# A change to a kernel

A Trainium2 kernel in raw Bass. Each change is traced through the code before it is run; then its result is given, and at the end why.

## The inputs

From the reference program:

~~~python
D_MODEL = 1024
BATCH = 1
SEQ = 1024
DEPTH = 1
DEC_BATCH = 1
DEC_SEQ = 64
PAST_LEN = 2048
CHUNK = 64
D_MIX = D_MODEL
POOL_WIDTH = D_MIX // 2
POOL_WINDOWS = (2, 4, 8, 16)
N_POOL_GROUPS = len(POOL_WINDOWS)
POOL_GROUP_W = POOL_WIDTH // N_POOL_GROUPS
POOL_HIST = max(POOL_WINDOWS) - 1
HEAD_DIM = 64
N_HEADS = (D_MIX - POOL_WIDTH) // HEAD_DIM
N_KV_HEADS = 2
GQ = N_HEADS // N_KV_HEADS
ATTN_WIDTH = N_HEADS * HEAD_DIM
KV_WIDTH = N_KV_HEADS * HEAD_DIM
IN_WIDTH = POOL_WIDTH + ATTN_WIDTH + 2 * KV_WIDTH
WINDOW = 128
PREV_CHUNKS = WINDOW // CHUNK
N_EXPERTS = 64
TOP_K = 6
N_EXPERT_GROUPS = 8
TOPK_GROUPS = 4
D_EXPERT = 256
D_SHARED = 256
ROUTED_SCALE = 2.5
EXPERT_BLOCK = 128
NORM_EPS = 1e-6
kernel_name = 'streaming_pool_swa_sink_moe'
_drawn_inputs = setup_inputs
def setup_inputs(seed: int = 0) -> dict:
    key = jax.random.key(seed)
    ks = jax.random.split(key, 24)
    def nrm(k, shape, scale):
        return jax.random.normal(k, shape, jnp.float32) * scale
    kv_rows = min(WINDOW, PAST_LEN)
    return {
        'x_prompt': nrm(ks[0], (BATCH, SEQ, D_MODEL), 1.0),
        'x_sample': nrm(ks[1], (DEC_BATCH, DEC_SEQ, D_MODEL), 1.0),
        'c_prompt': nrm(ks[2], (BATCH, D_MODEL), 1.0),
        'c_sample': nrm(ks[3], (DEC_BATCH, D_MODEL), 1.0),
        'state_pool': nrm(ks[4], (DEPTH, DEC_BATCH, POOL_HIST, POOL_WIDTH), 1.0),
        'cache_k': nrm(ks[5], (DEPTH, DEC_BATCH, kv_rows, N_KV_HEADS, HEAD_DIM), 1.0),
        'cache_v': nrm(ks[6], (DEPTH, DEC_BATCH, kv_rows, N_KV_HEADS, HEAD_DIM), 1.0),
        'w_ada': nrm(ks[7], (DEPTH, D_MODEL, 6 * D_MODEL), 0.5 * D_MODEL ** -0.5),
        'b_ada': nrm(ks[8], (DEPTH, 6 * D_MODEL), 0.02),
        'norm_gains': 1.0 + nrm(ks[9], (DEPTH, 4, D_MODEL), 0.05),
        'w_in': nrm(ks[10], (DEPTH, D_MODEL, IN_WIDTH), D_MODEL ** -0.5),
        'w_pool': nrm(ks[11], (DEPTH, N_POOL_GROUPS, POOL_GROUP_W, POOL_GROUP_W), POOL_GROUP_W ** -0.5),
        'pool_scale': 1.0 + nrm(ks[12], (DEPTH, POOL_WIDTH), 0.05),
        'attn_sinks': nrm(ks[13], (DEPTH, N_HEADS), 0.5),
        'w_out': nrm(ks[14], (DEPTH, D_MIX, D_MODEL), D_MIX ** -0.5),
        'w_router': nrm(ks[15], (DEPTH, D_MODEL, N_EXPERTS), D_MODEL ** -0.5),
        'router_bias': nrm(ks[16], (DEPTH, N_EXPERTS), 0.01),
        'w_gate': nrm(ks[17], (DEPTH, N_EXPERTS, D_MODEL, D_EXPERT), D_MODEL ** -0.5),
        'w_up': nrm(ks[18], (DEPTH, N_EXPERTS, D_MODEL, D_EXPERT), D_MODEL ** -0.5),
        'w_down': nrm(ks[19], (DEPTH, N_EXPERTS, D_EXPERT, D_MODEL), D_EXPERT ** -0.5),
        'ws_gate': nrm(ks[20], (DEPTH, D_MODEL, D_SHARED), D_MODEL ** -0.5),
        'ws_up': nrm(ks[21], (DEPTH, D_MODEL, D_SHARED), D_MODEL ** -0.5),
        'ws_down': nrm(ks[22], (DEPTH, D_SHARED, D_MODEL), D_SHARED ** -0.5),
    }
def setup_inputs(seed=0):
    import zlib
    import numpy as np
    out = dict(_drawn_inputs(seed))
    spreads = {}
    factors = {'attn_sinks': 8.0}
    for name, (base, spread) in spreads.items():
        noise = np.random.default_rng([zlib.crc32(name.encode()), seed]).standard_normal(out[name].shape)
        drawn = base * np.exp(spread * noise) if base else spread * noise
        out[name] = __import__('jax').numpy.asarray(drawn.astype(out[name].dtype))
    for name, factor in factors.items():
        out[name] = (out[name] * factor).astype(out[name].dtype)
    return out
~~~

## The kernel

This version passes the check below. Parts that the changes do not touch are left out, as marked.

~~~python
from contextlib import ExitStack
import concourse.bass as bass
from concourse import mybir
F32 = mybir.dt.float32
F32R = mybir.dt.float32r
BF16 = mybir.dt.bfloat16
I32 = mybir.dt.int32
U32 = mybir.dt.uint32
ALU = mybir.AluOpType
ACT = mybir.ActivationFunctionType
AX = mybir.AxisListType
P = 128
D = 1024
KD = D // P
SEQ, DEC = 1024, 64
N = SEQ + DEC
NT = -(-N // P)
ROWS = [min(P, N - P * t) for t in range(NT)]
CHUNK = 64
PW = 512
WINDOWS = (2, 4, 8, 16)
NG = len(WINDOWS)
HIST = max(WINDOWS) - 1
HD = 64
NJ = 4
KV = 128
WIN = 128
INW = PW + 512 + 2 * KV
NE, TOPK, EG, TOPG = 64, 6, 8, 4
DE = 256
KF = DE // P
SCALE_R = 2.5
EPS = 1e-6
MAX_TILES = -(-(N * TOPK + NE * P) // P)
GROUPS, GROUP = 7, 8
AHEAD = 3
assert NE - 1 + GROUPS * GROUP >= MAX_TILES and GROUP % 2 == 0 and NE % 2 == 0
TAB = NE + GROUPS * GROUP + AHEAD
RING = 4
HIS = 2
SBUF_AT = 16512
PIECES = 4
WSLOT = KD * 2 * DE + KF * D
UL = HIST + SEQ + HIST + DEC
US = HIST + SEQ
KL = SEQ + WIN + DEC
BLOCKS = [(0, 512), (512, 512), (1024, DEC)]
CHUNKS = [(0, 0, 64, "v", -1), (64, 0, 128, "v", 0)]
# ... lines 49 to 51 left out
def build(nc, x_prompt, x_sample, c_prompt, c_sample, state_pool, cache_k, cache_v, w_ada, b_ada,
# ... lines 53 to 55 left out
    with ExitStack() as ctx:
        def sb(name, shape, dt=F32):
            return ctx.enter_context(nc.sbuf_tensor(name, shape, dt))
        def sem(name):
            return ctx.enter_context(nc.semaphore(name))
        h2_rows = nc.dram_tensor("h2_rows", (N, D), F32, kind="Internal").ap()
        x1_rows = nc.dram_tensor("x1_rows", (N, D), F32, kind="Internal").ap()
        y_acc = nc.dram_tensor("y_acc", (N + P, D), F32, kind="Internal").ap()
        BIG, TR, XS, RW = RING * WSLOT, KD * N, NT * D, 4 * 2 * D
# ... lines 65 to 69 left out
        def f32r_at(name, where, n):
            return nc.alloc_sbuf_tensor_at(name, [P, n], F32R, offset=SBUF_AT + 4 * where)
# ... lines 72 to 74 left out
        MAT = KD * DE
# ... lines 76 to 80 left out
        mods = sb("mods", [P, 2 * KD, 2])
        a1 = sb("a1", [P, KD, 2])
# ... lines 83 to 113 left out
        hT = tr[:, :].rearrange("p (k n) -> p k n", k=KD)
        def tr_at(at, n):
            return tr[:, at:at + n]
# ... lines 117 to 121 left out
        def f32r_tiles(name, where, k):
            return f32r_at(name, where, k * P)[:, :].rearrange("p (k n) -> p k n", k=k)
        xTh, xTl = f32r_tiles("xTh", BIG + 6 * D, KD), f32r_tiles("xTl", BIG + 7 * D, KD)
        aTh, aTl = f32r_tiles("aTh", BIG + 8 * D, KF), f32r_tiles("aTl", BIG + 5 * D + 2 * DE, KF)
        def at(a, n):
            return big[:, a:a + n]
# ... lines 128 to 150 left out
        def g_buf(n):
            at_g[0] += n
            assert at_g[0] <= WSLOT - 2 * D
            return at(at_g[0] - n, n)
# ... lines 155 to 157 left out
        def x1_t(t):
            return at(WSLOT + D * t, D)
        def y_t(t):
            return at((3 * WSLOT + D * t) % BIG, D)
        def xf(t):
            return xs[:, WSLOT + D * (t % 3):WSLOT + D * (t % 3 + 1)]
# ... lines 164 to 168 left out
        def s_buf(n):
            at_s[0] += n
            assert at_s[0] <= NT * D
            return xs[:, at_s[0] - n:at_s[0]]
# ... lines 173 to 188 left out
        def h_buf(n):
            at_h[0] += n
            assert at_h[0] <= 3 * 2 * D
            return hb[:, at_h[0] - n:at_h[0]]
# ... lines 193 to 200 left out
        def small_g(n, k=NT):
            return g_buf(n * k).rearrange("p (t n) -> p t n", t=k)
# ... lines 203 to 208 left out
        ps = ctx.enter_context(nc.psum_tensor("ps", [P, 8, 512], F32))
        def bank(b):
            return ps[:, b, :]
        def pair(b):
            return ps[:, b:b + 2, :].rearrange("p b n -> p (b n)")
        const_pool = sem("const_pool")
# ... lines 215 to 228 left out
        ada_mm = sem("ada_mm")
        mods_s = sem("mods_s")
        row_mm = sem("row_mm")
        row_s = sem("row_s")
        dchain = sem("dchain")
        achain = sem("achain")
        pchain = sem("pchain")
        ss_s = sem("ss_s")
        ms_s = sem("ms_s")
        sq_s = sem("sq_s")
        rstd_s = sem("rstd_s")
        xn_s = sem("xn_s")
        ht_mm = sem("ht_mm")
        ht_s = sem("ht_s")
        misc_mm = sem("misc_mm")
        misc_ev = sem("misc_ev")
        uz_s = sem("uz_s")
        proj_mm = sem("proj_mm")
        ev_s = sem("ev_s")
        outs_mm = sem("outs_mm")
        outs_ev = sem("outs_ev")
        stored = sem("stored")
        outs_st = sem("outs_st")
        pool_st = sem("pool_st")
# ... lines 253 to 265 left out
        pv_mm = sem("pv_mm")
        o_s = sem("o_s")
# ... lines 268 to 297 left out
        shy_st = [sem(f"shy_st{b}") for b in range(2)]
# ... lines 299 to 325 left out
        added = sem("added")
# ... lines 327 to 332 left out
        def chained(eng, s):
            n = [0]
            def link(ins):
                n[0] += 1
                ins.then_inc(s, 1)
                eng.wait_ge(s, n[0])
            return link
        def rows_of(prompt, sample, t):
            return prompt[0, P * t:P * (t + 1), :] if t < SEQ // P else sample[0, :, :]
# ... lines 342 to 349 left out
        N_U = len(groups)
        for g in range(3):
            groups.append(("v", g, 0, 0))
        N_V = len(groups)
# ... lines 354 to 356 left out
        N_PROJ = len(groups)
# ... lines 358 to 360 left out
        VECS = [(2, 0, 1), (3, 2, None), (4, 1, 2), (5, 3, 3)]
        LAST_U = N_V + 10
        ROWS_AT = [6, N_U, N_V + 3, N_V + 9]
        def evac_group(eng, n, kind, c, a, n_):
            src = bank(n % 4)
            def copy(out, in_):
                return eng.activation(out, in_, ACT.Copy)
            if kind == "v":
                if c < 2:
                    return copy(vt[:, 4 * c:4 * c + 4, :], src.rearrange("p (t n) -> p t n", t=4))
                return copy(vt[0:DEC, 9, :], src[0:DEC, 0:KV])
            if kind == "pool":
                out, sc = hT[:, c, a:a + n_], colv[:, 96 + c:97 + c]
                return eng.activation(out, src[:, 0:n_], ACT.Copy, scale=sc)
            if c < NG:
                to = HIST + a if a < SEQ else US + HIST
                return copy(u[:, c, to:to + n_], src[:, 0:n_])
            if c < 8:
                return copy(q[:, c - 4, a:a + n_], src[:, 0:n_])
            to = a if a < SEQ else SEQ + WIN
            return copy(kT[:, to:to + n_], src[:, 0:n_])
        NCH = len(CHUNKS)
        def raw_of(e, m):
            return raw[m][:, bass.ds(((e + 1) & (RING - 1)) * WSLOT, MAT)]
        def lo_of(e, m, n=1):
            return lor[:, bass.ds(((e + 1) & (RING - 1)) * WSLOT + m * MAT, n * MAT)]
        def hi_of(e, m, n=1):
            if m == 2:
                return hi_dn[:, bass.ds((e & (HIS - 1)) * WSLOT, MAT)]
            return hi_gu[:, bass.ds((e & (HIS - 1)) * WSLOT + m * MAT, n * MAT)]
        def split_rest(eng, e, m):
            return eng.tensor_tensor(lo_of(e, m), raw_of(e, m), hi_of(e, m).bitcast(F32), ALU.subtract)
        def raw_at(m, s):
            return raw[m][:, s * WSLOT:s * WSLOT + MAT]
        def sh_raw(m):
            return raw_at(m, 3)
        def sh_lo(m):
            return lor[:, 3 * WSLOT + m * MAT:3 * WSLOT + (m + 1) * MAT]
        def sh_hi(m):
            return hi_dn[:, 0:MAT] if m == 2 else hi_gu[:, m * MAT:(m + 1) * MAT]
        def tiles(eng, tile, last):
            with eng.Fori(0, NE // 2 - 1) as p:
                tile(p * 2 + 1, 1)
                tile(p * 2 + 2, 0)
            with eng.Fori(0, GROUPS) as g:
                with eng.If(g * GROUP + (NE - 1) <= last):
                    with eng.Fori(0, GROUP // 2) as p:
                        for odd in (1, 0):
                            i = g * GROUP + p * 2 + (NE - odd)
                            with eng.If(i <= last):
                                tile(i, odd)
        def last_tile(eng, last, step):
            for odd in range(2):
                with eng.If((last & 1) == odd):
                    step(last, odd)
        block = ctx.enter_context(nc.Block())
        @block.sync
        def _(sp):
# ... lines 419 to 431 left out
            for t in range(6, NT):
                sp.wait_ge(ht_mm, t - 5)
                sp.dma_start(xb[t - 6][0:ROWS[t], :], rows_of(x_prompt, x_sample, t)).then_inc(x_in[t], 16)
            sp.dma_start(wpool, w_pool[0].rearrange("g c d -> c g d")).then_inc(wpool_s, 16)
# ... lines 436 to 452 left out
            sp.wait_ge(proj_mm, N_PROJ)
            sp.dma_start(wo[:, 0:NG, :], w_out[0, 0:PW].rearrange("(k p) n -> p k n", p=P)).then_inc(w_out_s, 16)
            for h in range(2):
                src = w_out[0, PW + 256 * h:PW + 256 * (h + 1)].rearrange("(j d) n -> d j n", d=HD)
                sp.dma_start(wo[64 * h:64 * h + 64, NG:NG + NJ, :], src).then_inc(w_out_s, 16)
            def load_gate_up(g, s):
                for m, v in enumerate((gate_v, up_v)):
                    src = v.rearrange("(g s) p n -> s g p n", s=RING)[s, bass.ds(g, 1)].rearrange("a p n -> (a p) n")
                    sp.dma_start(raw_at(m, (s + 1) % RING), src).then_inc(gu_slot[s], 16)
            def load_down(g, s):
                src = down_v.rearrange("(g s) p k n -> s g p k n", s=RING)[s, bass.ds(g, 1)].rearrange("a p k n -> (a p) k n")
                sp.dma_start(raw_at(2, (s + 1) % RING).rearrange("p (k n) -> p k n", k=KF), src).then_inc(dn_slot[s], 16)
            def load_expert(g, s):
                load_gate_up(g, s)
                load_down(g, s)
            sp.wait_ge(pv_mm, NCH)
            sp.wait_ge(outs_st, 64)
            for t in range(3):
# ... lines 471 to 491 left out
            for t in range(NT):
                sp.wait_ge(shy_s, t + 1)
                sp.dma_start(y_acc[P * t:P * t + ROWS[t], :], shy[t % 2][0:ROWS[t], :]).then_inc(shy_st[t % 2], 16)
                if t in (4, 5):
                    sp.wait_ge(gu_slot[t - 4], 32)
# ... lines 497 to 499 left out
            for b in range(2):
                sp.wait_ge(shy_st[b], 16 * ((NT + 1 - b) // 2))
            sp.wait_ge(shd_mm, NT)
            sp.wait_ge(tables, 1)
# ... lines 504 to 536 left out
            last = sp.value_load(lasti[0:1, NE - 1:NE], min_val=NE - 1, max_val=MAX_TILES - 1)
            sp.wait_ge(added, 16 * (last + 3))
            for t in range(NT):
                sp.dma_start(y_t(t)[0:ROWS[t], :], y_acc[P * t:P * t + ROWS[t], :]).then_inc(y_in[t], 16)
# ... lines 541 to 546 left out
        def _(pool):
            link = chained(pool, pchain)
            pool.dma_start(sink[0:64, :], attn_sinks[0:1, 0:NJ].to_broadcast([64, NJ])).then_inc(misc_in, 16)
            pool.dma_start(sink[64:128, :], attn_sinks[0:1, NJ:2 * NJ].to_broadcast([64, NJ])).then_inc(misc_in, 16)
            pool.dma_start(rbias[:, :], router_bias[0:1, :].to_broadcast([P, NE])).then_inc(misc_in, 16)
            pool.dma_start(wrt[:, :, :].rearrange("p k n -> p (k n)"), w_router[0].rearrange("(p k) n -> p (k n)", k=KD)).then_inc(misc_in, 16)
# ... lines 553 to 556 left out
            for r in (0, P // 2):
                pool.dma_start(y_acc[N + r:N + r + P // 2, :], x_prompt[0, r:r + P // 2, :]).then_inc(added, 16)
            link(pool.memset(ident[:, :], 0.0))
            pool.affine_select(out=ident[:, :], in_=ident[:, :], compare_op=ALU.not_equal, fill=1.0, base=0,
# ... lines 561 to 586 left out
            for n, (qc, _, _, _, _) in enumerate(CHUNKS):
                if n >= 2:
                    pool.wait_ge(sc_mm, n - 1)
                for h in range(2):
                    r = slice(64 * h, 64 * h + 64)
                    pool.tensor_copy(qbd[n % 2][r, :, r], q[r, :, qc:qc + CHUNK]).then_inc(qbd_s, 1)
                    pool.wait_ge(qbd_s, 2 * n + h + 1)
            def rest(out, of, hi):
                return pool.tensor_tensor(out, of, hi.bitcast(F32), ALU.subtract)
            def sh_x(t):
                r = slice(0, ROWS[t])
                pool.wait_ge(xh_s, t + 1)
                rest(Xl[t % 2][:, :, r], hT[:, :, P * t:P * t + ROWS[t]], Xh[t % 2][:, :, r]).then_inc(xl_s, 1)
            for t in range(NT):
                r, c = slice(0, ROWS[t]), t // (SEQ // P)
# ... lines 602 to 616 left out
            def sh_act(t):
                r = slice(0, ROWS[t])
                pool.wait_ge(ath_s, t + 1)
                rest(aTsl[:, :, r], actTs[:, :, r], aTsh[:, :, r]).then_inc(sht_s, 1)
# ... lines 621 to 627 left out
                    pool.wait_ge(sht_mm, t)
                pool.tensor_tensor(acts[r, :], sgs[r, :], ups[r, :], ALU.mult).then_inc(sha_s, 1)
                if t + 2 < NT:
                    sh_x(t + 2)
            pool.wait_ge(xl_s, NT)
            for b in range(2):
                ins = pool.memset(xg[b], 0.0)
            ins.then_inc(uz_s, 1)
            sh_act(NT - 1)
            for b in range(2):
                pool.wait_ge(shy_st[b], 16 * ((NT + 1 - b) // 2))
            pool.wait_ge(added, 32)
            gather_bound, add_bound = pool.to_reg(N - 1), pool.to_reg(N + P - 1)
            def gather(i, b):
                pool.wait_ge(idx_s, i + 1)
                pool.sem_inc(pool_turn, 1)
                pool.indirect_dma_start(out=xg[b], out_offset=None, in_=h2_rows,
                                        in_offset=bass.IndirectOffsetOnAxis(ap=idxg[b][:, 0:1], axis=0),
                                        bounds_check=gather_bound, oob_is_err=False).then_inc(gathered[b], 16)
            def scatter_add(i, b):
                pool.wait_ge(added, 16 * (i + 2))
                pool.wait_ge(yw_s, i + 2)
                pool.sem_inc(pool_turn, 1)
                pool.indirect_dma_start(out=y_acc, out_offset=bass.IndirectOffsetOnAxis(ap=idxs[b][:, 0:1], axis=0),
                                        in_=yw[b], in_offset=None, bounds_check=add_bound,
                                        compute_op=ALU.add).then_inc(added, 16)
            def down_rest(e):
                pool.wait_ge(round_d, e + 1)
                split_rest(pool, e, 2).then_inc(lo_d, 1)
            pool.wait_ge(uz_s, 3)
            gather(0, 0)
            gather(1, 1)
            pool.wait_ge(xt_mm, 1)
            gather(2, 0)
            down_rest(0)
            pool.wait_ge(xt_mm, 2)
            gather(3, 1)
            pool.wait_ge(tables, 1)
            last = pool.value_load(lasti[0:1, NE - 1:NE], min_val=NE - 1, max_val=MAX_TILES - 1)
            def tile(i, odd):
                f = pool.value_load(ftab[0:1, bass.ds(i, 1)], min_val=0, max_val=2)
                e = pool.value_load(etab[0:1, bass.ds(i, 1)], min_val=0, max_val=NE - 1)
                with pool.If(f > 0):
                    down_rest(e)
                pool.wait_ge(xt_mm, i + 2)
                gather(i + AHEAD, 1 - odd)
                scatter_add(i - 1, 1 - odd)
# ... lines 675 to 677 left out
                r = slice(0, ROWS[t])
                pool.wait_ge(fin_g, t + 1)
                pool.tensor_tensor(x1_t(t)[r, :], x1_t(t)[r, :], y_t(t)[r, :], ALU.add).then_inc(fin_s[0], 1)
        @block.scalar
        def _(act):
            link = chained(act, achain)
            act.wait_ge(colv_s, 1)
            act.activation(sil[:, :, :].rearrange("p k c -> p c k"), colv[:, 80:96].rearrange("p (c k) -> p c k", c=2),
                           ACT.Silu).then_inc(sil_s, 1)
            act.wait_ge(ms_s, 1)
            for g in range(3):
                three = range(3 * g, 3 * g + 3)
                for t in three:
                    r = slice(0, ROWS[t])
                    act.wait_ge(x_in[t], 16)
                    ins = act.activation(pair(4)[r, :], xb[t % 6][r, :], ACT.Square, accum_out=ss[r, t:t + 1])
                    if t < 3 * g + 2:
                        link(ins)
                    else:
                        ins.then_inc(ss_s, 1)
                act.wait_ge(ms_s, g + 2)
                act.activation(rstd[:, 3 * g:3 * g + 3], ss[:, 3 * g:3 * g + 3], ACT.Sqrt).then_inc(sq_s, 1)
                act.wait_ge(rstd_s, g + 1)
                for t in three:
                    r = slice(0, ROWS[t])
                    act.activation(xb[t % 6][r, :], xb[t % 6][r, :], ACT.Copy, scale=rstd[r, t:t + 1]).then_inc(xn_s, 1)
                if g == 0:
                    for b in range(4):
                        act.wait_ge(ada_mm, b + 1)
                        act.activation(mrow[:, 512 * b:512 * (b + 1)], bank(b)[0:2, :], ACT.Copy).then_inc(mrow_s, 1)
            for n, (kind, c, a, n_) in enumerate(groups):
                act.wait_ge(proj_mm, n + 1)
                evac_group(act, n, kind, c, a, n_).then_inc(ev_s, 1)
                if n == N_PROJ - 1:
                    act.wait_ge(outs_mm, 2)
                    act.wait_ge(row_s, 8)
                    act.activation(outst_p[:, 0, :], bank(4)[0:HIST, :], ACT.Copy)
                    act.activation(outst_p[:, 1, :], bank(5)[0:HIST, :], ACT.Copy)
                    act.activation(outst_k[:, 0, :], bank(6)[:, 0:KV], ACT.Copy)
                    act.activation(outst_k[0:DEC, 1, :], bank(6)[0:DEC, KV:2 * KV], ACT.Copy).then_inc(outs_ev, 1)
                    act.wait_ge(outs_ev, 1)
                    act.dma_start(pool_p[0, 0], outst_p[:, 0, :]).then_inc(outs_st, 16)
# ... lines 720 to 722 left out
            def exps(n):
                b, nk = n % 3, CHUNKS[n][2]
                act.wait_ge(mx_s, n + 1)
                if n >= 3:
                    act.wait_ge(pt_mm, n - 2)
                act.activation(small[:, b, 3, :], small[:, b, 2, :], ACT.Exp)
                for j in range(NJ):
                    src = ps[:, 2 * (n % 2) + j // 2, 192 * (j % 2):192 * (j % 2) + nk]
                    ins = act.activation(probs[b][:, j, 0:nk], src, ACT.Exp, bias=small[:, b, 1, j:j + 1],
                                         scale=HD ** -0.5, accum_out=small[:, b, 4, j:j + 1])
                ins.then_inc(ex_s, 1)
            def copy_pta(n):
                act.wait_ge(pt_mm, n + 1)
                if n >= 2:
                    act.wait_ge(pv_mm, n - 1)
                nk = CHUNKS[n][2]
                if nk >= 128:
                    act.activation(pta[n % 2], bank(4).rearrange("p (j n) -> p j n", j=NJ), ACT.Copy).then_inc(pta_s, 1)
                else:
                    act.sem_inc(pta_s, 1)
            for m in range(NCH + 2):
                if m < NCH:
                    exps(m)
                if m >= 2:
                    copy_pta(m - 2)
            def h2t_copy(t):
                act.wait_ge(h2t_mm, t + 1)
                act.activation(hT[:, :, P * t:P * t + ROWS[t]],
                               pair(4).rearrange("p (k n) -> p k n", k=KD)[:, :, 0:ROWS[t]], ACT.Copy).then_inc(h2t_s, 1)
            def round_x(t):
                r = slice(0, ROWS[t])
                act.wait_ge(h2t_s, t + 1)
                if t >= 2:
                    act.wait_ge(shg_mm, t - 1)
                act.activation(Xh[t % 2][:, :, r], hT[:, :, P * t:P * t + ROWS[t]], ACT.Copy).then_inc(xh_s, 1)
            for t in range(NT):
                r = slice(0, ROWS[t])
# ... lines 760 to 762 left out
                if t >= 1:
                    act.wait_ge(h2_s, t)
                act.activation(junkf[r, :], pair(2 * (t % 2))[r, :], ACT.Square, accum_out=ss1[r, t:t + 1]).then_inc(ssm_s, 1)
                if t >= 1:
                    h2t_copy(t - 1)
                if 3 <= t < 6:
                    act.wait_ge(wsh_s, 48)
                    act.activation(sh_hi(t - 3), sh_raw(t - 3), ACT.Copy).then_inc(wsh_hi, 1)
                act.wait_ge(msm_s, t + 1)
                act.activation(r1[r, t:t + 1], ss1[r, t:t + 1], ACT.Sqrt).then_inc(sqm_s, 1)
# ... lines 773 to 777 left out
            def round_gate_up(e):
                act.wait_ge(gu_ready, e + 1)
                for m in range(2):
                    act.activation(hi_of(e, m), raw_of(e, m), ACT.Copy).then_inc(round_gu, 1)
            def round_down(e):
                act.wait_ge(dn_ready, e + 1)
                act.activation(hi_of(e, 2), raw_of(e, 2), ACT.Copy).then_inc(round_d, 1)
            def sh_silu(t):
                r = slice(0, ROWS[t])
                act.wait_ge(shg_mm, t + 1)
                if t >= 1:
                    act.wait_ge(sha_s, t)
                act.activation(sgs[r, :], bank(2)[r, 0:DE], ACT.Silu).then_inc(shs_s, 1)
                act.activation(ups[r, :], bank(2)[r, DE:2 * DE], ACT.Copy).then_inc(shs_s, 1)
            def sh_tail(t):
                r = slice(0, ROWS[t])
                act.wait_ge(shd_mm, t + 1)
                if t >= 2:
                    act.wait_ge(shy_st[t % 2], 16 * (t // 2))
                act.activation(shy[t % 2][r, :], pair(0)[r, :], ACT.Copy).then_inc(shy_s, 1)
            def at_copy(t):
                r = slice(0, ROWS[t])
                act.wait_ge(sht_mm, t + 1)
                src = bank(3)[:, 0:DE].rearrange("p (k n) -> p k n", k=KF)[:, :, r]
                act.activation(actTs[:, :, r], src, ACT.Copy)
                act.activation(aTsh[:, :, r], src, ACT.Copy).then_inc(ath_s, 1)
            sh_silu(0)
            for b in range(3):
# ... lines 806 to 824 left out
            def round_next(i):
                f = act.value_load(ftab[0:1, bass.ds(i + 1, 1)], min_val=0, max_val=2)
                e = act.value_load(etab[0:1, bass.ds(i + 1, 1)], min_val=0, max_val=NE - 1)
                with act.If(f > 1):
                    round_gate_up(e + 1)
            def xt_copy(i):
                act.wait_ge(xt_mm, i + 1)
                act.activation(xTh, pair(0).rearrange("p (k n) -> p k n", k=KD), ACT.Copy).then_inc(xt_s, 1)
            def silu_of(i):
                act.wait_ge(gu_mm, i + 1)
                act.activation(sg, bank(4)[:, 0:DE], ACT.Silu).then_inc(silu_s, 1)
            def at_copy(i):
                act.wait_ge(at_mm, i + 1)
                act.activation(aTh, bank(5)[:, 0:DE].rearrange("p (k n) -> p k n", k=KF), ACT.Copy).then_inc(at_s, 1)
            def y_of(i, b):
                act.wait_ge(slot_col, i + 1)
                act.wait_ge(dn_mm, i + 1)
                act.activation(yw[b], pair(2), ACT.Copy, scale=wcol[b][:, 0:1]).then_inc(yw_s, 1)
            act.wait_ge(tables, 1)
            act.wait_ge(shd_mm, NT)
# ... lines 845 to 851 left out
            def tile(i, odd):
                f = act.value_load(ftab[0:1, bass.ds(i, 1)], min_val=0, max_val=2)
                e = act.value_load(etab[0:1, bass.ds(i, 1)], min_val=0, max_val=NE - 1)
                at_copy(i - 1)
                with act.If(f > 0):
                    round_down(e)
                act.wait_ge(gu_mm, i + 1)
                act.wait_ge(act_s, i)
                act.activation(sg, bank(4)[:, 0:DE], ACT.Silu).then_inc(silu_s, 1)
                xt_copy(i + 1)
                round_next(i)
                y_of(i - 1, 1 - odd)
# ... lines 864 to 878 left out
        def _(dve):
# ... lines 880 to 888 left out
            def mean_eps(s):
                return dve.tensor_scalar(s, s, 1.0 / D, EPS, ALU.mult, ALU.add)
            def rms_of_three(g):
                dve.wait_ge(ss_s, g + 1)
                mean_eps(ss[:, 3 * g:3 * g + 3]).then_inc(ms_s, 1)
                dve.wait_ge(sq_s, g + 1)
                dve.reciprocal(rstd[:, 3 * g:3 * g + 3], rstd[:, 3 * g:3 * g + 3]).then_inc(rstd_s, 1)
            rms_of_three(0)
            dve.wait_ge(mcol_mm, 1)
            dve.wait_ge(colv_s, 1)
            link(dve.tensor_tensor(mods[:, :, :], bank(6)[:, 0:4 * KD].rearrange("p (r c) -> p r c", c=2),
                                   colv[:, 0:2 * KD].unsqueeze(2).to_broadcast([P, 2 * KD, 2]), ALU.add))
            dve.scalar_tensor_tensor(a1[:, :, :], mods[:, KD:2 * KD, :], 1.0,
                                     colv[:, 48:48 + KD].unsqueeze(2).to_broadcast([P, KD, 2]), ALU.add, ALU.mult)\
                .then_inc(mods_s, 1)
            dve.wait_ge(mods_s, 1)
            rms_of_three(1)
            for t in range(NT):
                c = t // (SEQ // P)
                if t == 3:
                    rms_of_three(2)
                dve.wait_ge(ht_mm, t + 1)
                src = pair(2 * (t % 2))
                for k in range(KD):
                    ins = dve.tensor_scalar(hT[:, k, P * t:P * t + ROWS[t]], src[:, P * k:P * k + ROWS[t]],
                                            a1[:, k, c:c + 1], mods[:, k, c:c + 1], ALU.mult, ALU.add)
                ins.then_inc(ht_s, 1)
            dve.wait_ge(misc_mm, 1)
            dve.tensor_copy(u[:, :, US:US + HIST], bank(4)[:, 0:NG * HIST].rearrange("p (g n) -> p g n", g=NG))
            dve.tensor_copy(kT[:, SEQ:SEQ + WIN], bank(5)[:, 0:WIN]).then_inc(misc_ev, 1)
            def pooling():
                dve.wait_ge(ev_s, N_U)
                dve.wait_ge(outs_mm, 1)
# ... lines 922 to 958 left out
            def maxima(n):
                b, nk = n % 3, CHUNKS[n][2]
                dve.wait_ge(sc_mm, n + 1)
                if n >= 3:
                    dve.wait_ge(pr_s, n - 2)
                s = ps[:, 2 * (n % 2):2 * (n % 2) + 2, 0:384].rearrange("p a (c n) -> p a c n", c=2)[:, :, :, 0:nk]
                v = small[:, b, :, :]
                link(dve.tensor_reduce(v[:, 0, :], s, AX.X, ALU.max))
                link(dve.scalar_tensor_tensor(v[:, 0, :], v[:, 0, :], HD ** -0.5, sink[:, :], ALU.mult, ALU.max))
                link(dve.tensor_scalar(v[:, 1, :], v[:, 0, :], -1.0, None, ALU.mult))
                dve.tensor_tensor(v[:, 2, :], sink[:, :], v[:, 1, :], ALU.add).then_inc(mx_s, 1)
            def normalise(n):
                b, nk = n % 3, CHUNKS[n][2]
                v = small[:, b, :, :]
                dve.wait_ge(ex_s, n + 1)
                link(dve.tensor_tensor(v[:, 5, :], v[:, 3, :], v[:, 4, :], ALU.add))
                link(dve.reciprocal(v[:, 6, :], v[:, 5, :]))
                dve.tensor_tensor(probs[b][:, :, 0:nk], probs[b][:, :, 0:nk],
                                  v[:, 6, :].unsqueeze(2).to_broadcast([P, NJ, nk]), ALU.mult).then_inc(pr_s, 1)
            def copy_ptb(n):
                dve.wait_ge(pt_mm, n + 1)
                if n >= 2:
                    dve.wait_ge(pv_mm, n - 1)
                if CHUNKS[n][2] % 128:
                    dve.tensor_copy(ptb[n % 2], bank(5)[0:64, :].rearrange("p (j n) -> p j n", j=NJ)).then_inc(ptb_s, 1)
                else:
                    dve.sem_inc(ptb_s, 1)
            def copy_o(n):
                dve.wait_ge(pv_mm, n + 1)
                qc = CHUNKS[n][0]
                dve.tensor_copy(hT[:, NG:NG + NJ, qc:qc + CHUNK],
                                bank(6 + n % 2)[:, 0:NJ * CHUNK].rearrange("p (j n) -> p j n", j=NJ)).then_inc(o_s, 1)
            dve.wait_ge(misc_in, 16 * 6)
            for m in range(NCH + 3):
                if m < NCH:
                    maxima(m)
                if 1 <= m <= NCH:
                    normalise(m - 1)
                if 2 <= m <= NCH + 1:
                    copy_ptb(m - 2)
                if m >= 3:
                    copy_o(m - 3)
            dve.wait_ge(row_s, 8)
            for t in range(NT):
                r, c = slice(0, ROWS[t]), t // (SEQ // P)
                dve.wait_ge(ssm_s, t + 1)
                mean_eps(ss1[r, t:t + 1]).then_inc(msm_s, 1)
                dve.wait_ge(sqm_s, t + 1)
                link(dve.reciprocal(r1[r, t:t + 1], r1[r, t:t + 1]))
                dve.scalar_tensor_tensor(tmpf[r, :], pair(2 * (t % 2))[r, :], r1[r, t:t + 1], rowsb[r, 0, c, :],
                                         ALU.mult, ALU.mult).then_inc(res_s, 1)
                dve.wait_ge(ssx_s, t + 1)
# ... lines 1011 to 1101 left out
            def one_hot(i, e=None):
                if e is None:
                    e = dve.value_load(etab[0:1, bass.ds(i, 1)], min_val=0, max_val=NE - 1)
                dve.scalar_tensor_tensor(oh, pos[:, bass.ds(e, 1), :].rearrange("p a t -> p t a").to_broadcast([P, NT, P]),
                                         base[:, bass.ds(i, 1)], iota1[:, :].unsqueeze(1).to_broadcast([P, NT, P]),
                                         ALU.subtract, ALU.is_equal).then_inc(oh_s, 1)
            def slots(i, b, first=False):
                s = bank(6)
                if not first:
                    dve.wait_ge(gathered[b], 8 * (i - b))
                dve.wait_ge(slot_mm, i + 1)
                dve.tensor_reduce(sl[:, 0:1], s[:, 0:2], AX.X, ALU.add)
                dve.tensor_reduce(wtab[:, bass.ds(i, 1)], s[:, 2:5], AX.X, ALU.add).then_inc(dstep, 1)
                dve.wait_ge(dstep, 2 * i + 1)
                dve.tensor_scalar(sl[:, 1:2], sl[:, 0:1], 0.0, padcol[:, 0:1], ALU.is_equal, ALU.mult).then_inc(dstep, 1)
                dve.wait_ge(dstep, 2 * i + 2)
                dve.scalar_tensor_tensor(itab[:, bass.ds(i, 1)], sl[:, 0:1], -1.0, sl[:, 1:2], ALU.add, ALU.add)
                dve.scalar_tensor_tensor(idxg[b][:, 0:1], sl[:, 0:1], -1.0, sl[:, 1:2], ALU.add, ALU.add).then_inc(idx_s, 1)
            def act_of(i):
                dve.wait_ge(silu_s, i + 1)
                dve.tensor_tensor(act_m, sg, bank(4)[:, DE:2 * DE], ALU.mult).then_inc(act_s, 1)
            def mat_rest(e, m):
                dve.wait_ge(round_gu, 2 * e + m + 1)
                split_rest(dve, e, m).then_inc(lo_gu, 1)
            def gate_up_rest(e):
                for m in range(2):
                    mat_rest(e, m)
            def xt_rest(i):
                dve.wait_ge(xt_s, i + 1)
                dve.tensor_tensor(xTl, pair(0).rearrange("p (k n) -> p k n", k=KD), xTh.bitcast(F32), ALU.subtract)\
                    .then_inc(xtl_s, 1)
            def at_rest(i):
                dve.wait_ge(at_s, i + 1)
                dve.tensor_tensor(aTl, bank(5)[:, 0:DE].rearrange("p (k n) -> p k n", k=KF), aTh.bitcast(F32), ALU.subtract)\
                    .then_inc(atl_s, 1)
            def slot_columns(i, b):
                dve.tensor_copy(wcol[b][:, 0:1], wtab[:, bass.ds(i, 1)])
                dve.tensor_copy(idxs[b][:, 0:1], itab[:, bass.ds(i, 1)]).then_inc(slot_col, 1)
# ... lines 1140 to 1155 left out
            def rests(i):
                f = dve.value_load(ftab[0:1, bass.ds(i + 1, 1)], min_val=0, max_val=2)
                e = dve.value_load(etab[0:1, bass.ds(i + 1, 1)], min_val=0, max_val=NE - 1)
                with dve.If(f > 1):
                    mat_rest(e + 1, 0)
                at_rest(i)
                with dve.If(f > 1):
                    mat_rest(e + 1, 1)
            rests(0)
            def tile(i, odd):
                act_of(i)
                xt_rest(i + 1)
                e = dve.value_load(etab[0:1, bass.ds(i + AHEAD + 1, 1)], min_val=0, max_val=NE - 1)
                slots(i + AHEAD, 1 - odd)
                dve.wait_ge(added, 16 * i)
                slot_columns(i - 1, 1 - odd)
                one_hot(i + AHEAD + 1, e)
                rests(i)
            tiles(dve, tile, last)
            dve.wait_ge(added, 16 * (last + 1))
            last_tile(dve, last, slot_columns)
            for g in range(3):
                three = slice(3 * g, 3 * g + 3)
                dve.wait_ge(fin_ss, g + 1)
                mean_eps(ss3[:, three]).then_inc(fin_ms, 1)
                dve.wait_ge(fin_sq, g + 1)
                link(dve.reciprocal(r3[:, three], r3[:, three]))
# ... lines 1183 to 1190 left out
        def _(pe):
            pe.wait_ge(const_pool, 1)
            pe.wait_ge(small_in, 16 * 5)
            pe.transpose(bank(7)[:, 0:100], stg[:, :], ident[0:100, 0:100]).then_inc(stg_t, 1)
            def transposes(t):
                r = slice(0, ROWS[t])
                pe.wait_ge(xn_s, t + 1)
                if t >= 2:
                    pe.wait_ge(ht_s, t - 1)
                for k in range(KD):
                    ins = pe.transpose(pair(2 * (t % 2))[:, P * k:P * k + ROWS[t]], xb[t % 6][r, P * k:P * (k + 1)],
                                       ident[r, r])
                ins.then_inc(ht_mm, 1)
            pe.wait_ge(sil_s, 1)
            for b in range(4):
                pe.wait_ge(ada_in[b], 16)
                for k in range(KD):
                    ins = pe.matmul(bank(b)[0:2, :], sil[:, k, :], ada[b][:, k, :], start=(k == 0), stop=(k == KD - 1))
                ins.then_inc(ada_mm, 1)
# ... lines 1210 to 1220 left out
            def ada_rows(i):
                pe.wait_ge(acc_s, 2 * KD * (i + 1))
                if i >= 1:
                    pe.wait_ge(row_s, 2 * i)
                for c in range(2):
                    for half in range(2):
                        ins = pe.matmul(bank((6 if c == 0 else 4) + half), ones[:, :], acc[c][:, 512 * half:512 * (half + 1)],
                                        start=True, stop=True)
                ins.then_inc(row_mm, 1)
            pe.wait_ge(w_in_s[0], 16)
            pe.wait_ge(misc_ev, 1)
            for n, (kind, c, a, n_) in enumerate(groups):
                if n == 0:
                    pe.wait_ge(ht_s, NT)
                if n == N_U:
                    pe.wait_ge(w_in_s[1], 16)
                if n == N_V:
                    pe.wait_ge(w_in_s[2], 16)
                if n in ROWS_AT:
                    ada_rows(ROWS_AT.index(n))
                if n >= 4:
                    pe.wait_ge(ev_s, n - 3)
                out = bank(n % 4)
                if kind == "ct":
                    for k in range(KD):
                        ins = pe.matmul(out[:, 0:n_], w1[:, k, P * c:P * (c + 1)], hT[:, k, a:a + n_], start=(k == 0), stop=(k == KD - 1))
                elif kind == "v":
                    for t in range(4 * c, min(4 * c + 4, NT)):
# ... lines 1249 to 1265 left out
                if n == N_PROJ - 1:
                    pe.wait_ge(ev_s, N_PROJ)
                    pe.transpose(bank(6)[:, 0:KV], kT[:, SEQ - WIN:SEQ], ident[:, :])
                    pe.transpose(bank(6)[0:DEC, KV:2 * KV], kT[:, SEQ + WIN:KL], ident[:, :]).then_inc(outs_mm, 1)
            def scores(n):
                b, (qc, kc, nk, _, _) = n % 2, CHUNKS[n]
                pe.wait_ge(qbd_s, 2 * (n + 1))
                if n >= 2:
                    pe.wait_ge(ex_s, n - 1)
                for j in range(NJ):
                    ins = pe.matmul(ps[:, 2 * b + j // 2, 192 * (j % 2):192 * (j % 2) + nk], qbd[b][:, j, :],
                                    kT[:, kc:kc + nk], start=True, stop=True)
                ins.then_inc(sc_mm, 1)
            def prob_t(n):
                b, nk = n % 3, CHUNKS[n][2]
                pe.wait_ge(pr_s, n + 1)
                if n >= 1:
                    pe.wait_ge(pta_s, n)
                    pe.wait_ge(ptb_s, n)
                for j in range(NJ):
                    if nk >= 128:
                        ins = pe.transpose(bank(4)[:, P * j:P * (j + 1)], probs[b][:, j, 0:128], ident[:, :])
                    if nk % 128:
                        ins = pe.transpose(bank(5)[0:64, P * j:P * (j + 1)], probs[b][:, j, nk - 64:nk], ident[:, :])
                ins.then_inc(pt_mm, 1)
            def pv(n):
# ... lines 1292 to 1295 left out
                if n >= 2:
                    pe.wait_ge(o_s, n - 1)
                for h in range(2):
                    r = slice(64 * h, 64 * h + 64)
# ... lines 1300 to 1302 left out
                    if nk % 128:
                        ins = pe.matmul(out, v[0:64, tile + 1, r], ptb[b][:, :, r], start=(nk == 64), stop=True)
                ins.then_inc(pv_mm, 1)
            pe.wait_ge(ev_s, len(groups))
            pe.wait_ge(outs_ev, 1)
            pe.wait_ge(vodd_s, 48)
            for m in range(NCH + 3):
# ... lines 1310 to 1313 left out
                if m >= 3:
                    pv(m - 3)
            pe.wait_ge(o_s, NCH)
            pe.wait_ge(w_out_s, 48)
            def mix(t):
                if t >= 2:
                    pe.wait_ge(res_s, t - 1)
                for half in range(2):
                    for k in range(KD):
                        ins = pe.matmul(bank(2 * (t % 2) + half)[0:ROWS[t], :], hT[:, k, P * t:P * t + ROWS[t]],
                                        wo[:, k, 512 * half:512 * half + 512], start=(k == 0), stop=(k == KD - 1))
                ins.then_inc(mix_mm, 1)
            def h2_t(t):
                r = slice(0, ROWS[t])
                pe.wait_ge(h2_s, t + 1)
                if t >= 1:
                    pe.wait_ge(h2t_s, t)
                for k in range(KD):
                    ins = pe.transpose(pair(4)[:, P * k:P * k + ROWS[t]], h2p[t % 2][r, P * k:P * (k + 1)], ident[r, r])
                ins.then_inc(h2t_mm, 1)
            def logits(t):
                pe.wait_ge(h2t_s, t + 1)
                out = bank(6 + t // 8)[0:ROWS[t], NE * (t % 8):NE * (t % 8 + 1)]
                for k in range(KD):
                    ins = pe.matmul(out, hT[:, k, P * t:P * t + ROWS[t]], wrt[:, k, :], start=(k == 0), stop=(k == KD - 1))
                ins.then_inc(log_mm, 1)
# ... lines 1340 to 1346 left out
            def passes(out, at_h, at_l, w_h, w_l, k, first, last):
                pe.matmul(out, at_h[:, k, :], w_h, start=first, stop=False)
                pe.matmul(out, at_h[:, k, :], w_l, start=False, stop=False)
                return pe.matmul(out, at_l[:, k, :], w_h, start=False, stop=last)
            def swiglu_in(b, xh, xl, wh, wl):
                gh, gl = [w.rearrange("p (m k n) -> p m k n", m=2, k=KD) for w in (wh, wl)]
                for k in range(KD):
                    ins = passes(bank(b), xh, xl, gh[:, :, k, :], gl[:, :, k, :], k, k == 0, k == KD - 1)
                return ins
            def swiglu_out(b, ah, al, wh, wl):
                for half in range(2):
                    c = slice(512 * half, 512 * half + 512)
                    dh, dl = [w.rearrange("p (k n) -> p k n", k=KF) for w in (wh, wl)]
                    for k in range(KF):
                        ins = passes(bank(b + half), ah, al, dh[:, k, c], dl[:, k, c], k, k == 0, k == KF - 1)
                return ins
            at_lo = 3 * WSLOT
            def sh_in(t):
                pe.wait_ge(xl_s, t + 1)
                if t >= 1:
                    pe.wait_ge(shs_s, 2 * t)
                swiglu_in(2, Xh[t % 2], Xl[t % 2], hi_gu[:, 0:2 * MAT], lor[:, at_lo:at_lo + 2 * MAT]).then_inc(shg_mm, 1)
            def sh_out(t):
                pe.wait_ge(sht_s, t + 1)
                if t >= 1:
                    pe.wait_ge(shy_s, t)
                swiglu_out(0, aTsh, aTsl, hi_dn[:, 0:MAT], lor[:, at_lo + 2 * MAT:at_lo + 3 * MAT]).then_inc(shd_mm, 1)
            def sh_t(t):
                r = slice(0, ROWS[t])
                pe.wait_ge(sha_s, t + 1)
                if t >= 1:
                    pe.wait_ge(shd_mm, t)
                for k in range(KF):
                    ins = pe.transpose(bank(3)[:, P * k:P * k + ROWS[t]], acts[r, P * k:P * (k + 1)], ident[r, r])
                ins.then_inc(sht_mm, 1)
# ... lines 1382 to 1401 left out
            def expert(i):
                return pe.value_load(etab[0:1, bass.ds(i, 1)], min_val=0, max_val=NE - 1)
            def slots(i, e=None, first=False):
                e = expert(i) if e is None else e
                if not first:
                    pe.wait_ge(idx_s, i)
                pe.wait_ge(oh_s, i + 1)
                for t in range(NT):
                    ins = pe.matmul(bank(6)[:, 0:5], oh[:, t, :], wp[:, t, bass.ds(e, 1), :].rearrange("p a c -> p (a c)"),
                                    start=(t == 0), stop=(t == NT - 1))
                ins.then_inc(slot_mm, 1)
            def x_t(i, b):
                pe.wait_ge(gathered[b], 8 * (i - b) + 16)
                for k in range(KD):
                    ins = pe.transpose(pair(0)[:, P * k:P * (k + 1)], xg[b][:, P * k:P * (k + 1)], ident[:, :])
                ins.then_inc(xt_mm, 1)
            def expert_in(i, e):
                pe.wait_ge(lo_gu, 2 * e + 2)
                pe.wait_ge(xtl_s, i + 1)
                swiglu_in(4, xTh, xTl, hi_of(e, 0, 2), lo_of(e, 0, 2)).then_inc(gu_mm, 1)
            def act_t(i):
                pe.wait_ge(act_s, i + 1)
                for k in range(KF):
                    ins = pe.transpose(bank(5)[:, P * k:P * (k + 1)], act_m[:, P * k:P * (k + 1)], ident[:, :])
                ins.then_inc(at_mm, 1)
            def expert_out(i, e):
                pe.wait_ge(yw_s, i + 1)
                pe.wait_ge(lo_d, e + 1)
                pe.wait_ge(atl_s, i + 1)
                swiglu_out(2, aTh, aTl, hi_of(e, 2), lo_of(e, 2)).then_inc(dn_mm, 1)
            sh_t(NT - 1)
            pe.wait_ge(tables, 1)
            slots(0, first=True)
            slots(1)
            sh_out(NT - 1)
            pe.wait_ge(shy_s, NT)
            x_t(0, 0)
            slots(2)
            expert_in(0, expert(0))
            x_t(1, 1)
            slots(3)
            last = pe.value_load(lasti[0:1, NE - 1:NE], min_val=NE - 1, max_val=MAX_TILES - 1)
            def tile(i, odd):
                e_out, e_in, e_next = expert(i - 1), expert(i), expert(i + AHEAD)
                act_t(i - 1)
                expert_in(i, e_in)
                x_t(i + 1, 1 - odd)
                slots(i + AHEAD, e_next)
                expert_out(i - 1, e_out)
# ... lines 1451 to 1453 left out
_INS = ["x_prompt", "x_sample", "c_prompt", "c_sample", "state_pool", "cache_k", "cache_v", "w_ada", "b_ada",
        "norm_gains", "w_in", "w_pool", "pool_scale", "attn_sinks", "w_out", "w_router", "router_bias",
        "w_gate", "w_up", "w_down", "ws_gate", "ws_up", "ws_down"]
_OUTS = [(1, SEQ, D), (1, DEC, D), (1, 1, HIST, PW), (1, 1, WIN, 2, HD), (1, 1, WIN, 2, HD),
         (1, 1, HIST, PW), (1, 1, WIN, 2, HD), (1, 1, WIN, 2, HD)]
def kernel(**inputs):
# ... lines 1460 to 1465 left out
    for name in _INS:
# ... lines 1467 to 1472 left out
        args.append(nc.dram_tensor(f"in_{name}_dram", a.shape, _mybir.dt.from_np(a.dtype), kind="ExternalInput").ap())
    for i, shape in enumerate(_OUTS):
        args.append(nc.dram_tensor(f"out_{i}_dram", shape, F32, kind="ExternalOutput").ap())
# ... lines 1476 to 1479 left out
~~~

## The check

Each version is built for the chip and then run in the instruction-level simulator with its race detector on. The run must end, and the outputs must be finite and agree with the reference within bounds. A version can fail by a data race, a semaphore race, a deadlock, NaN or inf, wrong values, a read of memory that it has not written, or a refusal by the build. The simulator fills memory that was never written with NaN and refuses most reads of bytes that still belong to an earlier tile. The race detector takes semaphore waits and drains, with what follows from them, as order. Queue order serves between TensorE's matmuls and transposes, except in the row-tile case below; on another engine it does not order a compute instruction's write after an earlier compute instruction's read, whatever the distance. It also counts as data races, when nothing orders them, two engines on one PSUM bank and 32-partition quadrant, reads included; two matmuls from different row tiles of one tiling mode into one bank and quadrant; and two Pool instructions in which different Q7 cores both read or both write the same 16 partitions, the cores being counted from each operand's start partition. A wait on an engine's compute instruction covers its earlier compute instructions. Most reads of SBUF or PSUM bytes last written under another tensor's name are refused, padding included.

## Change 1, to the kernel above

~~~diff
--- before.py
+++ after.py
@@ -240,6 +240,7 @@
         xn_s = sem("xn_s")
         ht_mm = sem("ht_mm")
         ht_s = sem("ht_s")
+        hta_s = sem("hta_s")
         misc_mm = sem("misc_mm")
         misc_ev = sem("misc_ev")
         uz_s = sem("uz_s")
@@ -634,9 +635,6 @@
                 ins = pool.memset(xg[b], 0.0)
             ins.then_inc(uz_s, 1)
             sh_act(NT - 1)
-            for b in range(2):
-                pool.wait_ge(shy_st[b], 16 * ((NT + 1 - b) // 2))
-            pool.wait_ge(added, 32)
             gather_bound, add_bound = pool.to_reg(N - 1), pool.to_reg(N + P - 1)
             def gather(i, b):
                 pool.wait_ge(idx_s, i + 1)
@@ -662,6 +660,9 @@
             down_rest(0)
             pool.wait_ge(xt_mm, 2)
             gather(3, 1)
+            for b in range(2):
+                pool.wait_ge(shy_st[b], 16 * ((NT + 1 - b) // 2))
+            pool.wait_ge(added, 32)
             pool.wait_ge(tables, 1)
             last = pool.value_load(lasti[0:1, NE - 1:NE], min_val=NE - 1, max_val=MAX_TILES - 1)
             def tile(i, odd):
@@ -684,6 +685,13 @@
             act.wait_ge(colv_s, 1)
             act.activation(sil[:, :, :].rearrange("p k c -> p c k"), colv[:, 80:96].rearrange("p (c k) -> p c k", c=2),
                            ACT.Silu).then_inc(sil_s, 1)
+            def modulate(t):
+                c = t // (SEQ // P)
+                act.wait_ge(ht_mm, t + 1)
+                for k in range(KD // 2, KD):
+                    ins = act.activation(hT[:, k, P * t:P * t + ROWS[t]], pair(2 * (t % 2))[:, P * k:P * k + ROWS[t]],
+                                         ACT.Identity, scale=a1[:, k, c:c + 1], bias=mods[:, k, c:c + 1])
+                ins.then_inc(hta_s, 1)
             act.wait_ge(ms_s, 1)
             for g in range(3):
                 three = range(3 * g, 3 * g + 3)
@@ -705,6 +713,9 @@
                     for b in range(4):
                         act.wait_ge(ada_mm, b + 1)
                         act.activation(mrow[:, 512 * b:512 * (b + 1)], bank(b)[0:2, :], ACT.Copy).then_inc(mrow_s, 1)
+                    act.wait_ge(mods_s, 1)
+                for t in three:
+                    modulate(t)
             for n, (kind, c, a, n_) in enumerate(groups):
                 act.wait_ge(proj_mm, n + 1)
                 evac_group(act, n, kind, c, a, n_).then_inc(ev_s, 1)
@@ -740,11 +751,18 @@
                     act.activation(pta[n % 2], bank(4).rearrange("p (j n) -> p j n", j=NJ), ACT.Copy).then_inc(pta_s, 1)
                 else:
                     act.sem_inc(pta_s, 1)
-            for m in range(NCH + 2):
+            def copy_o(n):
+                act.wait_ge(pv_mm, n + 1)
+                qc = CHUNKS[n][0]
+                act.activation(hT[:, NG:NG + NJ, qc:qc + CHUNK],
+                               bank(6 + n % 2)[:, 0:NJ * CHUNK].rearrange("p (j n) -> p j n", j=NJ), ACT.Copy).then_inc(o_s, 1)
+            for m in range(NCH + 3):
                 if m < NCH:
                     exps(m)
-                if m >= 2:
+                if 2 <= m <= NCH + 1:
                     copy_pta(m - 2)
+                if m >= 3:
+                    copy_o(m - 3)
             def h2t_copy(t):
                 act.wait_ge(h2t_mm, t + 1)
                 act.activation(hT[:, :, P * t:P * t + ROWS[t]],
@@ -902,14 +920,13 @@
                                      colv[:, 48:48 + KD].unsqueeze(2).to_broadcast([P, KD, 2]), ALU.add, ALU.mult)\
                 .then_inc(mods_s, 1)
             dve.wait_ge(mods_s, 1)
-            rms_of_three(1)
             for t in range(NT):
                 c = t // (SEQ // P)
-                if t == 3:
-                    rms_of_three(2)
+                if t in (3, 6):
+                    rms_of_three(t // 3)
                 dve.wait_ge(ht_mm, t + 1)
                 src = pair(2 * (t % 2))
-                for k in range(KD):
+                for k in range(KD // 2):
                     ins = dve.tensor_scalar(hT[:, k, P * t:P * t + ROWS[t]], src[:, P * k:P * k + ROWS[t]],
                                             a1[:, k, c:c + 1], mods[:, k, c:c + 1], ALU.mult, ALU.add)
                 ins.then_inc(ht_s, 1)
@@ -983,21 +1000,14 @@
                     dve.tensor_copy(ptb[n % 2], bank(5)[0:64, :].rearrange("p (j n) -> p j n", j=NJ)).then_inc(ptb_s, 1)
                 else:
                     dve.sem_inc(ptb_s, 1)
-            def copy_o(n):
-                dve.wait_ge(pv_mm, n + 1)
-                qc = CHUNKS[n][0]
-                dve.tensor_copy(hT[:, NG:NG + NJ, qc:qc + CHUNK],
-                                bank(6 + n % 2)[:, 0:NJ * CHUNK].rearrange("p (j n) -> p j n", j=NJ)).then_inc(o_s, 1)
             dve.wait_ge(misc_in, 16 * 6)
-            for m in range(NCH + 3):
+            for m in range(NCH + 2):
                 if m < NCH:
                     maxima(m)
                 if 1 <= m <= NCH:
                     normalise(m - 1)
                 if 2 <= m <= NCH + 1:
                     copy_ptb(m - 2)
-                if m >= 3:
-                    copy_o(m - 3)
             dve.wait_ge(row_s, 8)
             for t in range(NT):
                 r, c = slice(0, ROWS[t]), t // (SEQ // P)
@@ -1197,6 +1207,7 @@
                 pe.wait_ge(xn_s, t + 1)
                 if t >= 2:
                     pe.wait_ge(ht_s, t - 1)
+                    pe.wait_ge(hta_s, t - 1)
                 for k in range(KD):
                     ins = pe.transpose(pair(2 * (t % 2))[:, P * k:P * k + ROWS[t]], xb[t % 6][r, P * k:P * (k + 1)],
                                        ident[r, r])
@@ -1232,6 +1243,7 @@
             for n, (kind, c, a, n_) in enumerate(groups):
                 if n == 0:
                     pe.wait_ge(ht_s, NT)
+                    pe.wait_ge(hta_s, NT)
                 if n == N_U:
                     pe.wait_ge(w_in_s[1], 16)
                 if n == N_V:
@@ -1432,8 +1444,8 @@
             sh_t(NT - 1)
             pe.wait_ge(tables, 1)
             slots(0, first=True)
+            sh_out(NT - 1)
             slots(1)
-            sh_out(NT - 1)
             pe.wait_ge(shy_s, NT)
             x_t(0, 0)
             slots(2)
~~~

### Trace

1. The hunks, in order.
- New semaphore `hta_s`.
- Pool: the waits on `shy_st[0..1]` and `added >= 32` move from before `gather(0, 0)` to after `gather(3, 1)`.
- ScalarE: new `modulate(t)` reads `pair(2*(t%2))` for k = 4..7, writes `hT[:, 4:8]`, increments `hta_s`. It is called after each group g, with `wait_ge(mods_s, 1)` at g = 0.
- ScalarE takes `copy_o` (banks 6/7 to `hT[:, 4:8]`, `o_s`); its loop runs to `NCH + 3`.
- VectorE: `rms_of_three(1)` moves to t = 3, `rms_of_three(2)` to t = 6; modulation covers k = 0..3.
- VectorE loses `copy_o`; its loop ends at `NCH + 2`.
- TensorE: added waits `hta_s >= t-1` and `hta_s >= NT`; `sh_out(NT-1)` moves before `slots(1)`.

2. Do the two modulation halves meet in one PSUM bank? `pair(b)` has 1024 columns; k = 0..3 is columns 0..511 (bank b), k = 4..7 is columns 512..1023 (bank b+1). VectorE reads banks 0 and 2, ScalarE banks 1 and 3. The Trainium skill, page "PSUM — Partial Sum Buffer", states that two engines collide on one bank and quadrant, reads included, and that different banks run clean. The halves are in different banks. TensorE rewrites the pair for tile t only after `ht_s >= t-1` and `hta_s >= t-1`, so both readers of tile t-2 are finished. The SBUF writes `hT[:, 0:4]` and `hT[:, 4:8]` are disjoint.

3. Operands of `modulate`. `ACT.Identity` with `[128,1]` fp32 SBUF scale and bias and a PSUM input: the Trainium skill, page "ScalarE: Activation LUTs", allows per-partition pointer scale and bias and lists identity among the functions present in every set. The result is in·a1 + mods, the same as `ALU.mult, ALU.add`. `a1` is written by the instruction that increments `mods_s`; `mods` is written earlier through `link`. `act.wait_ge(mods_s, 1)` precedes the first call.

4. Can the new order form a cycle? NT = 9.
- g = 0: ScalarE squares 0..2 (`ss_s`=1), VectorE `ms_s`=2, Sqrt, `rstd_s`=1, `xn_s`=3, mrow copies, wait for `mods_s`. `mods_s` needs `mcol_mm`, issued in TensorE lines 1210 to 1220, which are left out. `modulate(0)` needs `ht_mm`=1; transposes 0 and 1 need only `xn_s`. Transpose 2 needs `ht_s`=1, `hta_s`=1, both reachable. VectorE does t = 0..2 with no rms wait between.
- g = 1: ScalarE squares 3..5 after `modulate(2)`; VectorE reaches `rms_of_three(1)` at t = 3 after tile 2. `ms_s`=3, `xn_s`=6. Transpose 3 needs `ht_s`=2, `hta_s`=2: met. Transpose 5 needs both at 4, given by tile 3.
- g = 2: `x_in[6..8]` need `ht_mm >= 1..3`, met. VectorE reaches `rms_of_three(2)` at t = 6. Transpose 8 needs both at 7; `hta_s` ends at 9.
With the old placement `rms_of_three(1)` would block VectorE ahead of tile 0 while ScalarE sat in `modulate(2)`; the moved call removes that. The transposes read rows that do not depend on `mods_s`, but their bank 0 holds ada results until `mrow_s`; the `mcol` matmuls consume `mrow`, so they fit ahead of the transposes. The chain runs to the end on the printed lines.

5. ScalarE neighbours in PSUM. Squares write `pair(4)`, banks 4 and 5, now later than before. TensorE's `misc_mm` writes of banks 4/5 are not printed. If they follow transpose 8, then `xn_s`=9 orders them after the last square, as the squares of g = 2 precede those copies. If they came earlier, the passing code would need its own wait on the squares. Bank 1 and 3 reuse by projection groups follows `hta_s >= 9` at n = 0, which also orders the matmul reads of `hT[:, 4:8]`. `ada_rows` at n = 6 uses banks 4..7 only.

6. `copy_o` on ScalarE. Loop order at step m: `exps(m)`, `copy_pta(m-2)`, `copy_o(m-3)`. `copy_o(0)` at m = 3 needs `pv_mm`=1; `pv(0)` needs `pta_s`, `ptb_s` for chunk 0, given at m = 2. TensorE issues `pv(0)` at its m = 3 after `scores(3)` (`ex_s >= 2`, done) and at most `prob_t(1)` (`pr_s`=2, `pta_s`=1, `ptb_s`=1), none behind `copy_o(0)`. For n = 5: `pv(5)` needs `o_s >= 4`, from ScalarE's m = 6; `copy_o(5)` is at m = 8. Last: m = NCH+2 gives `o_s` = NCH, which `pe.wait_ge(o_s, NCH)` needs. VectorE's shorter loop still reaches `copy_ptb(NCH-1)` at m = NCH+1.
Banks: `pv(n+2)` rewrites bank 6+n%2 after `o_s >= n+1`. VectorE's reads in this phase are banks 0..3 and 5. `o_s` now has a single incrementing engine.

7. Write after read on `hT[:, 4:8]`. Earlier readers are the projection matmuls, before `pv(0)` in TensorE order; `pv_mm >= 1` covers them. The earlier writer is `modulate`, ordered by `hta_s`=9, then TensorE, then `pv_mm`. What did VectorE lose with `wait_ge(pv_mm, …)`? Its next work waits `ssm_s >= t+1`, from ScalarE's square, which follows `copy_o(NCH-1)` and its `pv_mm >= NCH` wait. The first instruction, `mean_eps(ss1)`, is behind that wait, so the order is retained by transitivity.

8. Pool: four gathers and `down_rest(0)` now run ahead of the moved waits. `y_acc` is first touched by `scatter_add` inside `tile`, still after both waits. The question is whether `xg[b]` shares bytes with `shy`, whose store DMAs `shy_st` guards. The allocation lines are left out. The printed `pool.memset(xg[b], 0.0)` already writes `xg` with only `xl_s >= NT` ahead of it, before the `shy_st` waits in both versions and before `sh_tail(8)` writes `shy[0]`. An overlap would have destroyed live data, so `xg` and `shy` are distinct. `gather(0, 0)` keeps `uz_s >= 3` and `idx_s >= 1`.

9. The gather source `h2_rows`. Its stores and their completion wait are left out. Could `shy_st` have been the only link to those stores, through waits on SP ahead of the `y_acc` stores? `idx_s` follows `slot_mm`, which follows `pe.wait_ge(tables, 1)`; whether that chain includes the store completion is not visible. This stays open, with no printed line showing a fault. `down_rest(0)` writes `lo_of(0, 2)` in slot 1 after `round_d >= 1`; ScalarE waits on `tables` and `shd_mm >= NT` in that region.

10. TensorE swap. `sh_out(8)` needs `sht_s`=9 and `shy_s`=8, produced from `sh_t(8)`, issued earlier; neither needs `slot_mm`=2. It writes banks 0/1, `slots` bank 6. `slots(1)` keeps `idx_s >= 1`. `x_t(0, 0)` still waits `shy_s >= NT` before rewriting `pair(0)`.

11. Weighing. The printed lines show no cycle, no shared bank and no unordered access. The riskiest new access is ScalarE's read of banks 1/3 beside VectorE and TensorE, closed by the k = 4 bank boundary and `pe.wait_ge(hta_s, t - 1)`. The residual risk is the early gathers of step 9, a possible data race resting on unseen lines. The forecast is a pass.

Verdict before the run: it passes the check (chance of passing: 66 in 100).

### Result

The version passed the check.

## Why change 1 passed

A near version deadlocked:

~~~text
DeadlockException: Deadlock detected!
simulate(): machine quiescent with 25 timeline(s) still parked — deadlock:
  core 0 I-1190: parked on SemWait { wait: SyncWait { sync_type: semaphore, id: 143, ant_name: Some("ht_mm"), wait_mode: sem_ge_imm, wait_value: Some(3), wait_reg: None }, receive_overhead_ns: 8 }
  core 0 I-2446: parked on SemWait { wait: SyncWait { sync_type: semaphore, id: 138, ant_name: Some("ss_s"), wait_mode: sem_ge_imm, wait_value: Some(2), wait_reg: None }, receive_overhead_ns: 7 }
[cut]
~~~

From that version to this one:

~~~diff
--- before.py
+++ after.py
@@ -921,9 +921,8 @@
                 .then_inc(mods_s, 1)
             dve.wait_ge(mods_s, 1)
-            rms_of_three(1)
             for t in range(NT):
                 c = t // (SEQ // P)
-                if t == 3:
-                    rms_of_three(2)
+                if t in (3, 6):
+                    rms_of_three(t // 3)
                 dve.wait_ge(ht_mm, t + 1)
                 src = pair(2 * (t % 2))
~~~

It holds because the waits of the first phase form no cycle. The rule comes from the code: each engine runs its stream in order, so a wait must not depend on work queued behind a wait that depends on it.

The weak place is `modulate`. ScalarE now squares group g+1 only after the `modulate` calls of group g. The line `if t in (3, 6): rms_of_three(t // 3)` makes VectorE ask for `ss_s >= 2` after tile 2 and for `ss_s >= 3` after tile 5.

The near version calls `rms_of_three(1)` before the loop, which gives this cycle:
- VectorE waits for `ss_s >= 2`: likely I-2446.
- That increment follows `modulate(2)`, which waits for `ht_mm >= 3`: likely I-1190. SP's `sp.wait_ge(ht_mm, t - 5)` at t = 8 waits for the same value.
- `transposes(2)` waits for `ht_s >= 1`, which VectorE gives only after tile 0, behind `rms_of_three(1)`.

`rms_of_three(2)` at t = 3 would close a second cycle: `ss_s >= 3` follows `modulate(5)`, which needs `ht_mm >= 6`, which needs `ht_s >= 4` from tile 3 (not run).

The early placement also stands in the original kernel. It was safe there because ScalarE had no `modulate` and so no `ht_mm` wait of its own before its squares. The squares of group 2 depended on `ht_mm >= 1..3` only through `x_in[6..8]`, and the `ht_s >= 1` that `transposes(2)` needs came from tile 0, ahead of `rms_of_three(2)` at t = 3. A chip run is not shown.

The trace in hindsight. Step 4 decided it and named the cycle that the near version shows.

False steps:
- Step 8, "only `xl_s >= NT` ahead of it": `pool.wait_ge(sht_mm, t)` also precedes the memsets.
- Step 8, "`y_acc` is first touched by `scatter_add`": Pool's two early DMAs into `y_acc[N + r:N + r + P // 2, :]` and SP's stores of `shy` write it earlier. Those are the writes that the moved waits guard, and `scatter_add` still follows the waits.
- Step 10, "`sht_s`=9 and `shy_s`=8, produced from `sh_t(8)`": `shy_s` = 8 comes from `sh_tail(7)`, after `shd_mm >= 8`.

Resting on left-out lines or a guess: step 4 (`mcol_mm` placement), step 5 (`misc_mm` writes), step 6 (position of `prob_t(1)`, the `pta_s` and `ptb_s` waits and the output bank of `pv`), step 8 (`xg` distinct from `shy`), step 9 (`h2_rows` stores). The pass settles these for the simulator: no deadlock and no race reported on banks 4/5, `xg` or `h2_rows`.

To carry over. When part of a PSUM evacuation moves onto an engine that also feeds an earlier stage of the same pipeline, run the semaphore counts of all engines in the loop by hand for each group. Check that every existing wait on output that this engine now produces behind a new wait still comes after the increments that this new wait needs.
